# A change to a kernel

A Trainium2 kernel in Tile for eight cores. Each change is traced through the code before it is run; then its result is given, and at the end why.

## The inputs

From the reference program:

~~~python
D_MODEL = 1024
BATCH = 1
SEQ = 256
DEPTH = 2
N_A_LAYERS = DEPTH // 2
N_B_LAYERS = DEPTH - N_A_LAYERS
N_DENSE = (DEPTH + 1) // 2
N_MOE = DEPTH // 2
HGRN_HEADS = 8
HGRN_HEAD_DIM = D_MODEL // HGRN_HEADS
HGRN_CHUNK = 64
NSA_HEADS = 16
NSA_KV_HEADS = 4
NSA_HPG = NSA_HEADS // NSA_KV_HEADS
NSA_HEAD_DIM = D_MODEL // NSA_HEADS
N_BRANCH = 3
CMP_BLOCK = 32
CMP_STRIDE = 16
CMP_HIDDEN = 256
SLC_BLOCK = 64
SLC_TOP = 16
WINDOW = 512
Q_BLOCK = 128
REL_BUCKETS = 32
REL_MAX_DIST = 2048
FFN_DIM = 2816
N_EXPERTS = 8
TOP_K = 2
EXPERT_DIM = 3584
NORM_EPS = 1e-6
NEG_INF = -1e30
FORCE_BONUS = 1e4
kernel_name = "hybrid_hgrn2_nsa_yoco_moe"
_drawn_inputs = setup_float32
def setup_float32(seed: int = 0) -> dict:
    key = jax.random.key(0)
    ks = jax.random.split(key, 32)
    f32 = jnp.float32
    H, dh, G = NSA_HEADS, NSA_HEAD_DIM, NSA_KV_HEADS
    def nrm(k, shape, fan_in):
        return jax.random.normal(k, shape, f32) * fan_in ** -0.5
    def gain(k, shape):
        return 1.0 + 0.02 * jax.random.normal(k, shape, f32)
    return {
        'x': jax.random.normal(ks[0], (BATCH, SEQ, D_MODEL), f32),
        'norm_mix_g': gain(ks[1], (DEPTH, D_MODEL)),
        'norm_ffn_g': gain(ks[2], (DEPTH, D_MODEL)),
        'a_w_in': nrm(ks[3], (N_A_LAYERS, D_MODEL, 4 * D_MODEL), D_MODEL),
        'a_w_out': nrm(ks[4], (N_A_LAYERS, D_MODEL, D_MODEL), D_MODEL),
        'a_onorm_g': gain(ks[5], (N_A_LAYERS, HGRN_HEAD_DIM)),
        'lb_param': 0.1 * jax.random.normal(ks[6], (DEPTH, D_MODEL), f32),
        'kv_norm_g': gain(ks[7], (D_MODEL,)),
        'w_kv': nrm(ks[8], (D_MODEL, N_BRANCH * 2 * G * dh), D_MODEL),
        'k_norm_g': gain(ks[9], (N_BRANCH, dh)),
        'cmp_pos_k': 0.02 * jax.random.normal(ks[10], (CMP_BLOCK, dh), f32),
        'cmp_w1_k': nrm(ks[11], (CMP_BLOCK * dh, CMP_HIDDEN), CMP_BLOCK * dh),
        'cmp_w2_k': nrm(ks[12], (CMP_HIDDEN, dh), CMP_HIDDEN),
        'cmp_pos_v': 0.02 * jax.random.normal(ks[13], (CMP_BLOCK, dh), f32),
        'cmp_w1_v': nrm(ks[14], (CMP_BLOCK * dh, CMP_HIDDEN), CMP_BLOCK * dh),
        'cmp_w2_v': nrm(ks[15], (CMP_HIDDEN, dh), CMP_HIDDEN),
        'b_w_in': nrm(ks[16], (N_B_LAYERS, D_MODEL, H * dh + N_BRANCH * H), D_MODEL),
        'b_w_out': nrm(ks[17], (N_B_LAYERS, H * dh, D_MODEL), H * dh),
        'b_qnorm_g': gain(ks[18], (N_B_LAYERS, dh)),
        'rel_bias': 0.2 * jax.random.normal(ks[19], (REL_BUCKETS, H), f32),
        'ffn_w_gu': nrm(ks[20], (N_DENSE, D_MODEL, 2 * FFN_DIM), D_MODEL),
        'ffn_w_down': nrm(ks[21], (N_DENSE, FFN_DIM, D_MODEL), FFN_DIM),
        'moe_router': nrm(ks[22], (N_MOE, D_MODEL, N_EXPERTS), D_MODEL),
        'moe_w_gu': nrm(ks[23], (N_MOE, N_EXPERTS, D_MODEL, 2 * EXPERT_DIM), D_MODEL),
        'moe_w_down': nrm(ks[24], (N_MOE, N_EXPERTS, EXPERT_DIM, D_MODEL), EXPERT_DIM),
    }
def setup_float32(seed=0):
    import zlib
    import numpy as np
    out = dict(_drawn_inputs(seed))
    spreads = {}
    factors = {'kv_norm_g': 5.87,
     'k_norm_g': 4.062,
     'cmp_pos_k': 22.76,
     'cmp_pos_v': 35.645,
     'b_qnorm_g': 3.703}
    for name, (base, spread) in spreads.items():
        noise = np.random.default_rng([zlib.crc32(name.encode()), seed]).standard_normal(out[name].shape)
        drawn = base * np.exp(spread * noise) if base else spread * noise
        out[name] = __import__('jax').numpy.asarray(drawn.astype(out[name].dtype))
    for name, factor in factors.items():
        out[name] = (out[name] * factor).astype(out[name].dtype)
    return out
def setup_inputs():
    return {k: jnp.asarray(v).astype(jnp.bfloat16) for k, v in setup_float32(0).items()}
~~~

## The kernel

This version passes the check below. Parts that the changes do not touch are left out, as marked.

~~~python
import math
from contextlib import ExitStack
import numpy as np
import ml_dtypes
import concourse.bass as bass
from concourse import mybir
AF = mybir.ActivationFunctionType
OP = mybir.AluOpType
AX = mybir.AxisListType
BF = mybir.dt.bfloat16
F32 = mybir.dt.float32
F16 = mybir.dt.float16
I32 = mybir.dt.int32
G8 = [list(range(8))]
LEVELS = [128, 64, 32, 16, 8, 4, 2, 1]
EPS = 1e-6
NEG = -1e30
ALLC = ("core_a", "core_b", "hbm")
def input_shard_spec():
    return {
        "ffn_w_down": (None, ALLC, None),
        "moe_router": (None, ALLC, None),
# ... lines 23 to 33 left out
def _np_consts():
# ... lines 35 to 51 left out
    cm = (q >= 16 * n + 31).astype(np.float32).reshape(128, 30)
    return small, ob.astype(bf), cm.astype(bf)
class _K:
    pass
def kernel(tc, ins, outs):
# ... lines 57 to 63 left out
    V, A, P, T, S = nc.vector, nc.scalar, nc.gpsimd, nc.tensor, nc.sync
    ET = mybir.EngineType
    SYNC = mybir.DependencyInfo(mybir.DependencyClass.Sync, mybir.DependencyReason.DATA)
    def gather8(dst, src):
        with tc.collective(replica_groups=G8, shared_outs=[dst], sems=1) as cc:
            (recv,) = cc.sems
            inc = cc.remote_dma_broadcast_einops(dst, src, remote_sem=recv, repeat="R p f -> S p R f")
            cc.wait_inc(recv, inc, acquire=[dst])
    def alltoall8(dst, src):
        with tc.collective(replica_groups=G8, shared_outs=[dst], sems=1) as cc:
            (recv,) = cc.sems
            inc = cc.remote_dma_broadcast_einops(dst, src, remote_sem=recv, rearrange="R p S f -> S p R f")
            cc.wait_inc(recv, inc, acquire=[dst])
    def after(d, i):
        tc.add_manual_dep(d.ins, i.ins.name, SYNC, reason="pace")
    bigs = []
    def paced(d, depth=3):
        if len(bigs) >= depth:
            after(d, bigs[-depth])
        bigs.append(d)
        return d
    def fl(ap):
        return ap.rearrange("p a b -> p (a b)")
    class Carve:
        def __init__(self, t, n):
            self.t, self.n, self.o = t, n, 0
        def get(self, n, dt=F32, parts=128):
            w = n * (2 if dt == F32 else 1)
            w = (w + 15) // 16 * 16
            assert self.o + w <= self.n, (self.o, w, self.n)
            v = self.t[0:parts, self.o:self.o + w]
            self.o += w
            if dt == F32:
                v = v.bitcast(F32)
            elif dt == F16:
                v = v.bitcast(F16)
            return v[:, 0:n]
    es = ExitStack()
    pp = es.enter_context(tc.sbuf_pool(name="pp", bufs=1))
    dp = es.enter_context(tc.tile_pool(name="dp", bufs=1, space=bass.MemoryType.DRAM))
    ps = es.enter_context(tc.psum_pool(name="ps", bufs=7))
    pw = es.enter_context(tc.psum_pool(name="pw", bufs=1))
    es.enter_context(tc.manual_schedule(engines={ET.PE, ET.Activation, ET.DVE, ET.SP}))
    SZ = {"gu": 8192, "wd": 4096, "am": 7168, "xg": 2048}
    def block(tag, name):
        n = SZ[tag[:2]]
        return Carve(pp.tile([128, n], BF, name=name, tag=tag), n)
    def bank(name, dt=F32):
        return ps.tile([128, 512 if dt == F32 else 1024], dt, name=name, tag="ps")
    gu_src = ins["moe_w_gu"][0, 0].rearrange("(k p) (u n) -> p k u n", p=128, u=2)
    wd_src = ins["moe_w_down"][0, 0].rearrange("(n p) d -> p n d", p=128)
    guc = [None] * 7
    wdc = [None] * 7
    SPLIT = {(1, 1): ((0, 2), (2, 5), (5, 8)), (4, 1): ((0, 1), (1, 3), (3, 6), (6, 8))}
    gul = [[] for _ in range(7)]
    def load_gu(c):
        guc[c] = pp.tile([128, 8, 2, 512], BF, name=f"gu{c}", tag=f"gu{c}")
        for h in range(2):
            for k0, k1 in SPLIT.get((c, h), ((0, 3), (3, 6), (6, 8))):
                gul[c].append(S.dma_start(out=guc[c][:, k0:k1, h, :], in_=gu_src[:, k0:k1, h, c * 512:(c + 1) * 512]))
                paced(gul[c][-1])
    CA = 768
    def load_wd(c):
        wdc[c] = pp.tile([128, 4, 1024], BF, name=f"wd{c}", tag=f"wd{c}")
        for hh in range(2):
            paced(S.dma_start(out=wdc[c][:, hh * 2:hh * 2 + 2, 0:CA], in_=wd_src[:, c * 4 + hh * 2:c * 4 + hh * 2 + 2, 0:CA]))
    def load_wd2(c):
        paced(S.dma_start(out=wdc[c][:, :, CA:1024], in_=wd_src[:, c * 4:c * 4 + 4, CA:1024]), 4)
    def table(n):
        A.preload_act_table_set(n)
    LNEXP, SILU = "natural_log_exp_and_others", "silu_and_others"
    zr = pp.tile([128, 512], BF, name="zr")
    wbank = pw.tile([128, 512], F32, name="wbank")
    def warm(n):
        for _ in range(n):
            T.matmul(wbank[:], zr[:, 0:128], zr[:], start=True, stop=True)
    cs = pp.tile([128, 384], BF, name="cs")
    ih = pp.tile([128, 128], F16, name="ih")
    ident, anti, sl8 = cs[:, 0:128], cs[:, 128:256], cs[:, 256:384]
    tril = sl8
    gRa = pp.tile([10, 128], BF, name="gRa")
    gTa = pp.tile([128, 10], F32, name="gTa")
    onr = pp.tile([1, 128], BF, name="onr")
    onT = pp.tile([128, 1], F32, name="onT")
    gRb = pp.tile([30, 128], BF, name="gRb")
    gTb = pp.tile([128, 30], F32, name="gTb")
    h2s = pp.tile([128, 2, 128], F32, name="h2s")
    h2T = pp.tile([128, 256], F32, name="h2T")
    ones = pp.tile([128, 128], BF, name="ones")
    onesm = pp.tile([128, 128], BF, name="onesm")
    onesf = pp.tile([128, 128], F32, name="onesf")
    wo = pp.tile([128, 8, 128], BF, name="wo")
    wr = pp.tile([128, 8], BF, name="wr")
    wrf = pp.tile([128, 8], F32, name="wrf")
    epsc = pp.tile([128, 1], F32, name="epsc")
# ... lines 159 to 183 left out
    H = b1.get(768, BF).rearrange("p (h n) -> p h n", h=2)
# ... lines 185 to 189 left out
    w1 = pp.tile([128, 2, 8, 256], BF, name="w1", tag="gu6")
    A.dma_start(out=cs[:], in_=d_small[:, :])
    S.dma_start(out=x, in_=ins["x"][0].rearrange("(j p) d -> p j d", p=128))
    A.dma_start(out=gRa[0:8, :], in_=ins["norm_mix_g"][0:1, :].rearrange("l (k d) -> (l k) d", d=128))
    A.dma_start(out=gRa[8:10, :], in_=ins["lb_param"][:, :])
    win_src = ins["a_w_in"][0].rearrange("(k p) (f n) -> p k f n", p=128, f=4)
    def load_win(f):
        S.dma_start(out=win[:, :, f, :], in_=win_src[:, :, f, bass.ds(pid * 128, 128)])
    def load_grb(lo, hi, src, c0=0, c1=128):
        S.dma_start(out=gRb[lo:hi, c0:c1], in_=src)
# ... lines 200 to 211 left out
    for u in range(2):
        paced(S.dma_start(out=wgu[:, :, u, :], in_=fgu[:, :, u, bass.ds(pid * 352, 352)]))
        if u == 0:
            load_grb(16, 17, ins["b_qnorm_g"][:, :], 64, 128)
            load_grb(17, 20, ins["k_norm_g"][:, :], 0, 64)
        else:
            load_grb(17, 20, ins["k_norm_g"][:, :], 64, 128)
            S.dma_start(out=ob, in_=d_ob[:, :])
# ... lines 220 to 223 left out
    scrd = dp.tile([2, 512], BF, name="scrd")
# ... lines 225 to 230 left out
    paced(S.dma_start(out=wq[:, :, 0:6], in_=bsrc[:, :, bass.ds(1024 + pid * 6, 6)]), 4)
    for i, s in enumerate(("k", "v")):
        S.dma_start(out=posr[i * 8:(i + 1) * 8, :], in_=ins["cmp_pos_" + s][:, :].rearrange("(a b) d -> a (b d)", b=2))
        S.dma_start(out=w2[:, i], in_=ins["cmp_w2_" + s][:, :].rearrange("(a p) n -> p a n", p=128))
    S.dma_start(out=cm, in_=d_cm[:, :].rearrange("p (j n) -> p j n", j=2))
    for i, s in enumerate(("k", "v")):
        for hh in range(2):
            paced(S.dma_start(out=w1[:, i, hh * 4:hh * 4 + 4], in_=ins["cmp_w1_" + s][hh * 512:(hh + 1) * 512, :].rearrange("(a p) n -> p a n", p=128)), 4)
# ... lines 239 to 247 left out
    iot32 = pp.tile([128, 256], F32, name="iot32", tag="xg")
    iot = pp.tile([128, 256], F16, name="iot")
# ... lines 250 to 253 left out
    def rstd_from_ss(dst, src, n):
        A.activation(dst, src, AF.Ln, scale=1.0 / n, bias=epsc[0:dst.shape[0], :])
        A.activation(dst, dst, AF.Exp, scale=-0.5)
    def rstd_tok(dst, ag, lo):
        V.tensor_reduce(dst, ag[:, :, lo // 2:lo // 2 + 2].rearrange("p r j -> p j r"), AX.X, OP.add)
        rstd_from_ss(dst, dst, 1024)
    def rstd_row(dst, r, dg, nm):
        for j in range(2):
            V.tensor_scalar(dg[:, j, :], ident, r[:, j:j + 1], None, OP.mult)
        pr = bank("pr" + nm)
        T.matmul(pr[:, 0:256], onesf[:], fl(dg), start=True, stop=True)
        A.copy(dst, pr[:, 0:256])
    P.tensor_copy(iot[:], iot32[:])
    for lv in range(2, 8):
# ... lines 268 to 270 left out
        P.tensor_scalar(bv[:, :, 0, :], sv[:, :, 0, :], -float(lv), None, OP.is_lt)
        P.tensor_scalar(bv[:, :, 1, :], sv[:, :, 1, :], float(lv), None, OP.is_gt)
    P.tensor_copy(xs, x[:, :, bass.ds(pid * 128, 128)])
    ssx = pp.tile([128, 2], F32, name="ssx")
    rsx = pp.tile([128, 2], F32, name="rsx")
    scr, scr2 = t4.get(1024, BF), t4.get(1024, BF)
    A.activation(scr, x[:, 0, :], AF.Square, accum_out=ssx[:, 0:1])
    V.tensor_tensor_reduce(scr2, x[:, 1, :], x[:, 1, :], 1.0, 0.0, OP.mult, OP.add, ssx[:, 1:2])
    pg = bank("pg", BF)
    T.transpose(pg[:, 0:10], gRa[:], cs[0:10, 0:10])
    V.tensor_copy(gTa[:], pg[:, 0:10])
    rstd_from_ss(rsx[:], ssx[:], 1024)
    lbc = pp.tile([128, 4], F32, name="lbc")
# ... lines 284 to 288 left out
    for j in range(2):
        V.tensor_scalar(dgx[:, j, :], ident, rsx[:, j:j + 1], None, OP.mult)
    for kk in range(4):
        pt = bank(f"pt{kk}", BF)
        for k2 in range(2):
            k = kk * 2 + k2
            for j in range(2):
                T.transpose(pt[:, k2 * 256 + j * 128:k2 * 256 + j * 128 + 128], x[:, j, k * 128:(k + 1) * 128], ident)
        for k2 in range(2):
            k = kk * 2 + k2
            if kk % 2 == 0:
                A.activation(xT[:, k, :], pt[:, k2 * 256:k2 * 256 + 256], AF.Copy, scale=gTa[:, k:k + 1])
            else:
                V.tensor_scalar(xT[:, k, :], pt[:, k2 * 256:k2 * 256 + 256], gTa[:, k:k + 1], None, OP.mult)
    prx = bank("prx")
    T.matmul(prx[:, 0:256], onesf[:], fl(dgx), start=True, stop=True)
    A.copy(rbx, prx[:, 0:256])
    V.tensor_copy(ih[:], ident)
    V.tensor_scalar(lbc[:, 0:1], lbc[:, 0:1], 1.0, None, OP.add)
    V.reciprocal(lbc[:, 0:1], lbc[:, 0:1])
    V.tensor_scalar(lbc[:, 1:2], lbc[:, 0:1], -1.0, 1.0, OP.mult, OP.add)
    V.tensor_scalar(lbc[:, 2:3], lbc[:, 0:1], 1.0, -1.0, OP.mult, OP.add)
    def proj_dim(name, f):
        p_ = bank(name)
        for k in range(8):
            T.matmul(p_[:, 0:256], win[:, k, f, :], xT[:, k, :], start=(k == 0), stop=(k == 7))
        return p_
    fs, ex, L1, L2, sig = (t0.get(256) for _ in range(5))
    t7 = block("xg", "t7")
    QK = t7.get(512, F16).rearrange("p (a t) -> p a t", a=2)
# ... lines 319 to 325 left out
    A.activation(ex, fs, AF.Exp, scale=-1.0)
    A.activation(L2, ex, AF.Ln, scale=lbc[:, 0:1], bias=one1)
    A.activation(L1, ex, AF.Ln, bias=one1)
    for lv in range(3, 9):
        V.tensor_scalar(big[:, 8 + lv, :], sl8, float(lv), None, OP.is_equal)
    V.tensor_scalar(big[:, 0, :], sl8, 0.0, None, OP.is_lt)
    V.tensor_scalar(big[:, 1, :], sl8, 0.0, None, OP.is_gt)
    V.tensor_scalar(big[:, 2, 0:64], sl8[:, 0:64], -1.0, None, OP.is_lt)
    V.tensor_scalar(big[:, 2, 64:128], sl8[:, 64:128], 1.0, None, OP.is_gt)
    V.tensor_tensor(lfT, L2, L1, OP.subtract)
    pq = proj_dim("pq", 0)
# ... lines 337 to 341 left out
    for j in range(2):
        T.transpose(plf[:, j * 128:(j + 1) * 128], lfT[:, j * 128:(j + 1) * 128], ih[:])
    V.tensor_copy(fl(lfh), plf[:, 0:256])
    A.activation(sig, L1, AF.Exp, scale=-1.0)
    V.tensor_tensor(QK[:, 1, :], pq[:, 0:256], rbx, OP.mult)
    V.tensor_scalar(QK[:, 0, :], sig, lbc[:, 2:3], lbc[:, 1:2], OP.mult, OP.add)
    bE = block("am", "bE")
    E = bE.get(2048, F16).rearrange("p (l t) -> p l t", l=8)
    M = bE.get(2048, F16).rearrange("p (l t) -> p l t", l=8)
    Am = bE.get(2048, F16).rearrange("p (l j s) -> p l j s", l=8, j=2)
    P.memset(Am[:, 0:2], 0.0)
    P.tensor_scalar(tril, sl8, 0.0, None, OP.is_gt)
    for lp in range(4):
        pd = bank(f"pd{lp}")
        for l2 in range(2):
            lv = lp * 2 + l2
            for j in range(2):
                c = big[:, j, :] if lv == 0 else big[:, lv + 1, :]
                T.matmul(pd[:, l2 * 256 + j * 128:l2 * 256 + (j + 1) * 128], lfh[:, j, :], c, start=True, stop=True)
        A.activation(fl(E[:, lp * 2:lp * 2 + 2, :]), pd[:], AF.Exp)
        for l2 in range(2):
            lv = lp * 2 + l2
            m = LEVELS[lv]
            qsrc = bass.AP(QK.tensor, QK.offset, [list(QK.ap[0]), [2 * m, 128 // m], [256 + m, 2], [1, m]])
            ev = E[:, lv, :].rearrange("p (n h m) -> p n h m", h=2, m=m)
            mv = M[:, lv, :].rearrange("p (n h m) -> p n h m", h=2, m=m)
            V.tensor_tensor(mv, ev, qsrc, OP.mult)
    for j in range(2):
        A.activation(vv[:, j, :], pv[:, j * 128:(j + 1) * 128], AF.Copy, scale=rsx[:, j:j + 1])
    pgt = proj_dim("pgt", 3)
    gm, sg = t0.get(256), fs
# ... lines 373 to 391 left out
    A.activation(ex, sg, AF.Exp, scale=-1.0)
    A.activation(L1, ex, AF.Ln, bias=one1)
    A.activation(L1, L1, AF.Exp, scale=-1.0)
    for lp in range(1, 4):
        pa = bank(f"pa{lp}")
        for l2 in range(2):
            lv = lp * 2 + l2 + 1
            for j in range(2):
                o = pa[:, l2 * 256 + j * 128:l2 * 256 + (j + 1) * 128]
                js = slice(j * 128, (j + 1) * 128)
                if lv < 8:
                    T.matmul(o, M[:, lv, js], M[:, lv, js], start=True, stop=True)
                else:
                    T.matmul(o, QK[:, 0, js], QK[:, 1, js], start=True, stop=True)
        V.tensor_tensor(
# ... lines 407 to 409 left out
    po = bank("po")
    T.matmul(po[:, 128:256], vv[:, 0, :], A0, start=True, stop=False, skip_group_check=True)
    for lv in range(8):
        for j in range(2):
            T.matmul(po[:, j * 128:(j + 1) * 128], vv[:, j, :], Am[:, lv, j, :], start=False, stop=(lv == 7), skip_group_check=True)
    pgb = bank("pgb", BF)
    T.transpose(pgb[:, 0:30], gRb[:], cs[0:30, 0:30])
# ... lines 417 to 426 left out
    A.activation(ors, ors, AF.Exp, scale=-0.5)
    A.copy(rrow, prr[0:2, :])
    oT = pp.tile([128, 256], F16, name="oT", tag="oo")
    V.tensor_tensor(oT[:], ors, sg, OP.mult)
    ag1 = pp.tile([128, 8, 256], F16, name="ag1", tag="wd4")
# ... lines 432 to 440 left out
    for j in range(2):
        T.transpose(pxs[:, j * 128:(j + 1) * 128], xs[:, j, :], ident)
    V.tensor_copy(xsT, pxs[:, 0:256])
    qg = pp.tile([128, 3], F32, name="qg")
    V.tensor_scalar(qg[:], gTb[:, 17:20], gTb[:, 16:17], 0.125, OP.mult, OP.mult)
    def fold():
        for k in range(8):
            kg, mg = gTb[:, 8 + k:9 + k], gTb[:, 22 + k:23 + k]
            A.activation(wB[:, k, 0:134], wq[:, k, :], AF.Copy, scale=mg)
            V.tensor_scalar(wC[:, k], wkv[:, k, 0:2, :], kg, None, OP.mult)
            V.tensor_scalar(wB[:, k, 134:390].rearrange("p (v b d) -> p v b d", v=2, b=2), wkv[:, k, 2:6, :].rearrange("p (b v) d -> p v b d", b=2), kg, None, OP.mult)
# ... lines 452 to 454 left out
    pay2f = pp.tile([128, 130], F32, name="pay2", tag="pay")
    pay2 = pay2f[:].bitcast(F16)
    V.tensor_tensor(h1T, ph[:, 0:256], xsT, OP.add)
    V.tensor_scalar(pay2[:, 0:256], h1T, gTb[:, 20:21], None, OP.mult)
    ph2 = bank("ph2")
    for j in range(2):
        for k in range(8):
            T.matmul(ph2[:, j * 128:(j + 1) * 128], ag1[:, k, j * 128:(j + 1) * 128], wao[:, k, :], start=(k == 0), stop=(k == 7))
    V.tensor_tensor(h1s, ph2[:, 0:256].rearrange("p (j d) -> p j d", j=2), xs, OP.add)
    sq2 = pp.tile([128, 2, 128], BF, name="sq2")
    def partial_ss(src, dst):
        A.activation(sq2[:, 0, :], src[:, 0, :], AF.Square, accum_out=dst[:, 0:1])
        return V.tensor_tensor_reduce(sq2[:, 1, :], src[:, 1, :], src[:, 1, :], 1.0, 0.0, OP.mult, OP.add, dst[:, 1:2])
    after(bigs[14], partial_ss(h1s, pay2f[:, 128:130]))
    ag2f = pp.tile([128, 8, 130], F32, name="ag2", tag="agf")
# ... lines 470 to 474 left out
    r1 = pp.tile([128, 2], F32, name="r1")
# ... lines 476 to 480 left out
    HS = [128, 128, 96]
    gss = [bF.get(512).rearrange("p (u t) -> p u t", u=2) for _ in range(3)]
    sls = [bF.get(256) for _ in range(3)]
    for j in range(2):
        V.tensor_scalar(dg1[:, j, :], ident, r1[:, j:j + 1], None, OP.mult)
    pgus = []
    for n in range(3):
# ... lines 488 to 505 left out
    a2a = pp.tile([128, 8, 256], F16, name="a2a", tag="wd4")
# ... lines 507 to 514 left out
    for i in range(4):
        j, h = i // 2, i % 2
        src = pys[i][:].rearrange("p (s d) -> p s d", s=4)
        a2l = (V.tensor_copy if h else A.copy)(a2v[:, h, :, j, :], src)
    after(gul[1][1], a2l)
    rcv = pp.tile([128, 8, 256], F16, name="rcv", tag="xg")
# ... lines 521 to 530 left out
    posb = pp.tile([128, 4], F32, name="posb")
    A.copy(posb[:], pb[:, 0:4])
    ph3 = bank("ph3")
    for j in range(2):
        for r in range(8):
            T.matmul(ph3[:, j * 128:(j + 1) * 128], rcv[:, r, j * 128:(j + 1) * 128], ident, start=(r == 0), stop=(r == 7))
    pay3f = pp.tile([128, 130], F32, name="pay3", tag="pay")
    pay3 = pay3f[:].bitcast(F16)
    V.tensor_tensor(h2T[:], ph3[:, 0:256], h1T, OP.add)
    A.copy(pay3[:, 0:256], h2T[:])
    ph4 = bank("ph4")
    for r in range(8):
        T.matmul(ph4[:, 0:256], ident, rcv[:, r, :], start=(r == 0), stop=(r == 7))
    V.tensor_tensor(h2s[:], ph4[:, 0:256].rearrange("p (j d) -> p j d", j=2), h1s, OP.add)
    after(gul[1][5], partial_ss(h2s, pay3f[:, 128:130]))
    ag3f = pp.tile([128, 8, 130], F32, name="ag3", tag="agf")
# ... lines 547 to 555 left out
    for k in range(8):
        T.transpose(pwt[k // 4][:, (k % 4) * 128:(k % 4 + 1) * 128], wo[:, k, :], ident)
    A.copy(woT[:, 0:512], pwt[0][:, 0:512])
    V.tensor_copy(woT[:, 512:1024], pwt[1][:, 0:512])
# ... lines 560 to 568 left out
    r2 = pp.tile([128, 2], F32, name="r2")
    rstd_tok(r2[:], ag3f, 256)
    r2q = pp.tile([128, 2], F32, name="r2q")
# ... lines 572 to 580 left out
    gat = pp.tile([128, 2, 6], F32, name="gat")
    fac = pp.tile([128, 2, 4], F32, name="fac")
    qn = bN.get(768, F16).rearrange("p (j a d) -> p j a d", j=2, a=6)
    pj = [None, None]
    def proj(j):
        pj[j] = bank(f"pj{j}")
        for k in range(8):
            T.matmul(pj[j][:, 0:390], ag3[:, k, j * 128:(j + 1) * 128], wB[:, k, :], start=(k == 0), stop=(k == 7))
# ... lines 589 to 592 left out
    for j in range(2):
        src = pjc[:, j * 128:(j + 1) * 128].rearrange("p (i d) -> p i d", i=2).unsqueeze(2).to_broadcast([128, 2, 2, 64])
        if j:
            V.tensor_scalar(kvd[:, j], src, r2[:, j:j + 1], None, OP.mult)
        else:
            A.activation(kvd[:, j], src, AF.Copy, scale=r2[:, j:j + 1])
    for i in range(2):
        for j in range(2):
            T.transpose(kvT[:, i * 256 + j * 128:i * 256 + (j + 1) * 128], kvd[:, j, i].rearrange("p a b -> p (a b)"), ih[:])
    kvv = kvT[:, 0:512].rearrange("p (i t) -> p i t", i=2)
    V.tensor_copy(kv0[0:64, :, 1:241], kvv[0:64, :, bass.ds(par, 240)])
# ... lines 604 to 611 left out
    def gates(j):
        V.tensor_scalar(gat[:, j, :], pj[j][:, 0:6], r2[:, j:j + 1], -40.0, OP.mult, OP.max)
    for j in range(2):
        A.activation(fl(sqj[j]), pj[j][:, 6:262], AF.Square)
        A.activation(vs[:, j, :], pj[j][:, 262:390], AF.Copy, scale=r2[:, j:j + 1])
    V.tensor_reduce(fac[:, 0, :], sqj[0], AX.X, OP.add)
    V.tensor_reduce(fac[:, 1, :], sqj[1], AX.X, OP.add)
    cpart = bN.get(60, F16)
    cpi = V.tensor_tensor(cpart.rearrange("p (a n) -> p a n", a=4), phd[:, 0:60].rearrange("p (a n) -> p a n", a=4), posb[:].unsqueeze(2).to_broadcast([128, 4, 15]), OP.add)
    after(gul[5][5], cpi)
    agc = pp.tile([128, 8, 60], F16, name="agc", tag="xg")
# ... lines 623 to 631 left out
    for b in range(2):
        A.activation(qn[:, 1, b, :], pj[1][:, 6 + 64 * b:70 + 64 * b], AF.Copy, scale=fac[:, 1, b:b + 1])
    for b in range(2):
        A.activation(qn[:, 1, 2 + 2 * b:4 + 2 * b, :], pj[1][:, 134 + 64 * b:198 + 64 * b].unsqueeze(1).to_broadcast([128, 2, 64]), AF.Copy, scale=fac[:, 1, 2 + b:3 + b])
    gates(1)
    sc = {}
    for h in range(2):
        for b in range(2):
            sc[h * 2 + b] = s_ = bank(f"sc{h}{b}")
            T.matmul(s_[:, 0:128], anti, H[:, h, 128:256], start=True, stop=False, skip_group_check=True)
            T.matmul(s_[:, 128:384], anti, H[:, h, 0:256], start=False, stop=False, skip_group_check=True)
    warm(5)
    pT = bank("pT", F16)
    pT0 = bank("pT0", F16)
    for i in range(3):
        for j in range(2):
            T.transpose((pT if i else pT0)[:, i * 256 + j * 128:i * 256 + (j + 1) * 128], qn[:, j, 2 * i:2 * i + 2, :].rearrange("p a b -> p (a b)"), ih[:])
    qT = bN.get(768, F16).rearrange("p (i t) -> p i t", i=3)
    kcT = bN.get(15, F16)
# ... lines 651 to 656 left out
    grp = (pid // 2) * 2
    V.tensor_tensor(cx.rearrange("p a n -> p (a n)").unsqueeze(1), agc[:, bass.ds(grp, 1), :], agc[:, bass.ds(grp + 1, 1), :], OP.add)
    V.tensor_tensor(cy, cx, cx, OP.mult)
    V.tensor_scalar(cy, cy, 0.044715, 1.0, OP.mult, OP.add)
    nm = pp.tile([128, 4, 2], F32, name="nm")
    sm = pp.tile([128, 6, 2], F32, name="sm")
    rs = pp.tile([128, 6, 2], F32, name="rs")
    Pb = b0.get(1536, F16).rearrange("p (i t) -> p i t", i=4)
    PT = bN.get(1536, F16).rearrange("p (i t) -> p i t", i=4)
# ... lines 666 to 668 left out
    nmc = pp.tile([128, 4], F32, name="nmc")
    warm(2)
    for h in range(2):
        hp = slice(h * 64, (h + 1) * 64)
        for b in range(2):
            s_ = sc[h * 2 + b]
            T.matmul(s_[:, 0:128], qT[hp, 0, 0:128], qT[hp, 1 + b, 0:128], start=False, stop=True, skip_group_check=True)
            T.matmul(s_[:, 128:384], qT[hp, 0, 128:256], qT[hp, 1 + b, :], start=False, stop=True, skip_group_check=True)
    SL = (slice(0, 128), slice(128, 384))
    g3 = gat[:].rearrange("p j (h b) -> p h b j", h=2)
    def maxes(i):
        for j in (1, 0):
            V.tensor_reduce(nm[:, i, j:j + 1], sc[i][:, SL[j]], AX.X, OP.max, negate=True)
    def exps(i):
        for j in (1, 0):
            A.activation(Pb[:, i, SL[j]], sc[i][:, SL[j]], AF.Exp, bias=nm[:, i, j:j + 1], accum_out=sm[:, i, j:j + 1])
    def scale(h):
        i = slice(h * 2, h * 2 + 2)
        V.tensor_tensor(rs[:, i, :], sm[:, i, :], g3[:, h, 1:3, :], OP.mult)
        V.reciprocal(rs[:, i, :], rs[:, i, :])
        for i in (h * 2, h * 2 + 1):
            for j in range(2):
                V.tensor_scalar(Pb[:, i, SL[j]], Pb[:, i, SL[j]], rs[:, i, j:j + 1], None, OP.mult)
    def max1(i, j):
        V.tensor_reduce(nm[:, i, j:j + 1], sc[i][:, SL[j]], AX.X, OP.max, negate=True)
    def exp1(i, j):
        A.activation(Pb[:, i, SL[j]], sc[i][:, SL[j]], AF.Exp, bias=nm[:, i, j:j + 1], accum_out=sm[:, i, j:j + 1])
# ... lines 696 to 700 left out
    A.activation(cy, cy, AF.Exp, scale=-2.0 * 0.7978845608028654)
    A.activation(cy, cy, AF.Ln, bias=one1)
    A.activation(cy, cy, AF.Exp, scale=-1.0)
# ... lines 704 to 714 left out
    for h in range(2):
        for j in range(2):
            T.matmul(scc[h][:, j * 15:15 + j * 15], anti, H[:, h, 31 + 128 * (1 - j):31 + 128 * (1 - j) + 225:16], start=(j == 0), stop=False, skip_group_check=True)
    pkt = pT0[:, 512:1024]
    ksq = bN.get(64, F32, 15)
# ... lines 720 to 727 left out
    warm(3)
    T.transpose(pkt[:, 0:15], fl(kcn), ih[0:15, 0:15])
    exps(2)
    maxes(3)
    V.tensor_scalar(kcT, pkt[:, 0:15], qg[:, 0:1], None, OP.mult)
    V.tensor_scalar(gat[:], gat[:], 1.0, None, OP.add)
    for h in range(2):
        hp = slice(h * 64, (h + 1) * 64)
        for j in range(2):
            T.matmul(scc[h][:, j * 15:15 + j * 15], qT[hp, 0, j * 128:(j + 1) * 128], kcT[hp, :], start=False, stop=True, skip_group_check=True)
    warm(2)
    scale(0)
# ... lines 740 to 749 left out
    scale(1)
    V.tensor_reduce(smc, cp, AX.X, OP.add)
    V.tensor_tensor(cp.rearrange("p (h j) n -> p h j n", h=2), cp.rearrange("p (h j) n -> p h j n", h=2), cm.unsqueeze(1).to_broadcast([128, 2, 2, 15]), OP.mult)
    V.tensor_tensor(rs[:, 4:6, :], sm[:, 4:6, :], g3[:, :, 0, :], OP.mult)
# ... lines 754 to 756 left out
    def tr(i):
        for q in range(3):
            T.transpose(ptps[i // 2][:, (i % 2) * 384 + q * 128:(i % 2) * 384 + (q + 1) * 128], Pb[:, i, q * 128:(q + 1) * 128], ih[:])
    poa = bank("poa")
    def pvs(h):
        o = poa[h * 64:(h + 1) * 64, :]
        for b in range(2):
            i = h * 2 + b
            T.matmul(o[:, 0:256], vs[:, 0, b * 64:(b + 1) * 64], PT[:, i, 0:256], start=(b == 0), stop=False, skip_group_check=True)
            T.matmul(o[:, 128:256], vs[:, 1, b * 64:(b + 1) * 64], PT[:, i, 256:384], start=False, stop=False, skip_group_check=True)
    tr(0)
    tr(1)
# ... lines 769 to 774 left out
    for i in range(4):
        T.transpose(pct[0:15, i * 128:(i + 1) * 128], cpb[:, i, :], ih[:])
    A.copy(cT, pct[0:15, 0:512])
    pvs(0)
    pvs(1)
    for h in range(2):
        T.matmul(poa[h * 64:(h + 1) * 64, 0:256], vc, cT[:, h * 256:(h + 1) * 256], start=False, stop=True, skip_group_check=True)
    oB = pp.tile([128, 256], F16, name="oB", tag="oo")
    after(gul[4][0], V.tensor_copy(oB[:], poa[:, 0:256]))
    ag4 = pp.tile([128, 8, 256], F16, name="ag4", tag="xg")
    gather8(ag4[:], oB[:])
    prt = bank("prt")
    for j in range(2):
        T.matmul(prt[:, j * 8:(j + 1) * 8], h2T[:, j * 128:(j + 1) * 128], wrf[:], start=(j == 0), stop=False, skip_group_check=True)
    warm(7)
    for c in (6, 5):
        load_wd(c)
    pay5f = pp.tile([128, 146], F32, name="pay5", tag="pay")
# ... lines 793 to 797 left out
    for j in range(2):
        for k in range(8):
            T.matmul(prt[:, j * 8:(j + 1) * 8], ag4[:, k, j * 128:(j + 1) * 128], wpr[:, k, :], start=False, stop=(k == 7), skip_group_check=True)
    V.tensor_tensor(h2s[:], pq2[:, 0:256].rearrange("p (j d) -> p j d", j=2), h2s[:], OP.add)
    partial_ss(h2s, pay5f[:, 144:146])
    after(gul[4][4], A.copy(pay5[:, 0:128], h2s[:, 0, :]))
    V.tensor_copy(pay5[:, 128:256], h2s[:, 1, :])
    V.tensor_copy(pay5f[:, 128:144], prt[:, 0:16])
    ag5f = pp.tile([128, 8, 146], F32, name="ag5", tag="agf")
# ... lines 807 to 812 left out
    warm(4)
    pgu_ = [bank(f"mg{i}") for i in range(3)]
    py_ = [bank(f"my{i}") for i in range(4)]
    for t_ in pgu_ + py_:
        T.matmul(t_[:], zr[:, 0:128], zr[:], start=True, stop=True)
    warm(6)
    pk = pgu_[0]
    r3 = pp.tile([128, 2], F32, name="r3")
    lg = pp.tile([128, 2, 8], F32, name="lg")
    top = pp.tile([128, 2, 8], F32, name="top")
    le = pp.tile([128, 2], F32, name="le")
    sel = pp.tile([128, 2], BF, name="sel")
    isf = pp.tile([128, 2], F32, name="isf")
    cnt = pp.tile([128, 4], I32, name="cnt")
    posn = pp.tile([128, 2], F32, name="posn")
    th = pp.tile([128, 2], F32, name="th")
    wt = pp.tile([128, 2], F32, name="wt")
    Sg = pp.tile([128, 2, 256], BF, name="Sg")
    Sw = pp.tile([128, 2, 256], F16, name="Sw")
    GT = pp.tile([128, 2, 256], F16, name="GT")
    V.tensor_reduce(lg[:].rearrange("p a b -> p (a b)"), ag5f[:, :, 128:144].rearrange("p r e -> p e r"), AX.X, OP.add)
    for j in range(2):
        V.max(top[:, j, :], lg[:, j, :])
    V.tensor_tensor(sel[:].unsqueeze(2), lg[:, :, bass.ds(pid, 1)], top[:, :, 1:2], OP.is_ge)
    V.tensor_reduce(r3[:], ag5f[:, :, 144:146].rearrange("p r j -> p j r"), AX.X, OP.add)
    rstd_from_ss(r3[:], r3[:], 1024)
    table(SILU)
    T.matmul(pk[:, 0:1], tril, sel[:, 0:1], start=True, stop=True)
    T.matmul(pk[:, 1:2], tril, sel[:, 1:2], start=True, stop=False)
    T.matmul(pk[:, 1:2], ones[:], sel[:, 0:1], start=False, stop=True)
    T.matmul(pk[:, 2:3], ones[:], sel[:, 0:1], start=True, stop=False)
    T.matmul(pk[:, 2:3], ones[:], sel[:, 1:2], start=False, stop=True)
    V.tensor_scalar(cnt[:, 0:1], pk[:, 2:3], 1.0, None, OP.max)
    warm(4)
    V.tensor_tensor(posn[:], pk[:, 0:2], sel[:], OP.mult)
    for j in range(2):
        V.tensor_scalar(Sg[:, j, :], iot[:], posn[:, j:j + 1], r3[:, j:j + 1], OP.is_equal, OP.mult)
    def shape_reg(c, mx, E=T, two=False):
        creg = E.value_load(cnt[0:1, c:c + 1], min_val=1, max_val=mx)
        out_ = [E.shape_register(c + i * 4) for i in range(2 if two else 1)]
        E.move_shape(out_, [[(1, creg)], [(1, creg), (256, 2)]][:len(out_)])
        return out_ if two else out_[0]
    sh = shape_reg(0, 256)
    shV, shV2 = shape_reg(0, 256, V, True)
    shS, shS2 = shape_reg(0, 256, A, True)
    xg = pp.tile([128, 8, 256], BF, name="xg", tag="xg")
    a5 = ag5[:, :, 0:256].rearrange("p r (j d) -> p r j d", j=2)
    for dp_ in range(4):
        for d in (dp_ * 2, dp_ * 2 + 1):
            o = py_[dp_][:, (d % 2) * 256:(d % 2) * 256 + 256]
            for j in range(2):
                T.matmul(o.shape_from_register(sh), a5[:, d, j, :], Sg[:, j, :].shape_from_register(sh), start=(j == 0), stop=(j == 1))
        for d in (dp_ * 2, dp_ * 2 + 1):
            o = py_[dp_][:, (d % 2) * 256:(d % 2) * 256 + 256]
            if dp_ % 2:
                A.activation(xg[:, d, :].shape_from_register(shS), o.shape_from_register(shS), AF.Copy, scale=gTb[:, d:d + 1])
            else:
                V.tensor_scalar(xg[:, d, :].shape_from_register(shV), o.shape_from_register(shV), gTb[:, d:d + 1], None, OP.mult)
    am = pp.tile([128, 28, 256], BF, name="am", tag="am")
    wops = [
        lambda: V.tensor_copy(le[:].unsqueeze(2), lg[:, :, bass.ds(pid, 1)]),
        lambda: V.tensor_tensor(th[:], top[:, :, 0], top[:, :, 1], OP.subtract),
        lambda: V.tensor_tensor(isf[:], le[:], top[:, :, 0], OP.is_ge),
        lambda: V.tensor_tensor(th[:], th[:], r3[:], OP.mult),
        lambda: A.activation(th[:], th[:], AF.Tanh, scale=0.5 / 64),
        lambda: V.scalar_tensor_tensor(wt[:], isf[:], -0.5, th[:], OP.add, OP.mult),
        lambda: V.tensor_scalar(wt[:], wt[:], 0.5, None, OP.add),
    ] + [
        lambda j=j: V.tensor_scalar(Sw[:, j, :], iot[:], posn[:, j:j + 1], wt[:, j:j + 1], OP.is_equal, OP.mult) for j in range(2)
    ] + [
        lambda: V.tensor_scalar(cnt[:, 1:2], cnt[:, 0:1], 128.0, 383.0, OP.is_gt, OP.mult),
        lambda: V.tensor_scalar(cnt[:, 2:3], cnt[:, 0:1], 128.0, 255.0, OP.is_gt, OP.mult),
        lambda: V.tensor_scalar(cnt[:, 1:3], cnt[:, 1:3], 1.0, None, OP.add),
    ]
    GO = [c * 4 + i for c in (0, 1, 5, 2, 3, 4, 6) for i in range(4)]
    DC = (6, 5, 4, 3, 2, 1, 0)
    for ni, n in enumerate(GO):
        b = pgu_[ni % 3]
        w = guc[n // 4]
        for u in range(2):
            for k in range(8):
                T.matmul(b[:, u * 256:(u + 1) * 256].shape_from_register(sh), w[:, k, u, (n % 4) * 128:(n % 4 + 1) * 128], xg[:, k, :].shape_from_register(sh), start=(k == 0), stop=(k == 7))
        sl = pp.tile([128, 256], F32, name="msl", bufs=2)
        A.activation(sl[:], b[:, 0:256], AF.Silu)
        V.tensor_tensor(am[:, n, :], sl[:], b[:, 256:512], OP.mult)
        if ni > 1 and wops:
            wops.pop(0)()
    pgt2 = pgu_[1][:].bitcast(F16)
    for c in range(2):
        for j in range(2):
            T.transpose(pgt2[:, c * 256 + j * 128:c * 256 + (j + 1) * 128], Sw[:, j, c * 128:(c + 1) * 128], ih[:])
    V.tensor_copy(fl(GT[:]), pgt2[:, 0:512])
    late = pp.tile([128, 8192], F16, name="late", tag="gu0")
    yT = late[:, 0:1536].rearrange("p (d c) -> p d c", d=6)
    yyA = late[:, 1536:3072].bitcast(BF).rearrange("p (c d) -> p c d", c=2)
    payA = late[:, 3072:4608].rearrange("p (s j q) -> p s j q", s=8, j=2)
    yyB = late[:, 4608:5120].bitcast(BF).rearrange("p (c d) -> p c d", c=2)
    payB = late[:, 5120:5632].rearrange("p (s j q) -> p s j q", s=8, j=2)
    res = late[:, 5888:7936].rearrange("p (j r d) -> p j r d", j=2, r=8)
    yTB = pp.tile([128, 2, 256], F16, name="yTB", tag="oo")
    P.memset(yT, 0.0)
    P.memset(yTB[:], 0.0)
    yB = py_[3]
    for j in range(2):
        A.copy(res[:, j], a5[:, :, j, :])
    def down_a(c):
        for i in range(4):
            for dd in range(6):
                o = py_[dd // 2][:, (dd % 2) * 256:(dd % 2) * 256 + 256]
                T.matmul(o.shape_from_register(sh), wdc[c][:, i, dd * 128:(dd + 1) * 128], am[:, c * 4 + i, :].shape_from_register(sh),
                         start=(c == DC[0] and i == 0 and dd % 2 == 0), stop=(c == DC[-1] and i == 3), skip_group_check=True)
    def down_b(c):
        for i in range(4):
            for dd in range(2):
                T.matmul(yB[:, dd * 256:(dd + 1) * 256].shape_from_register(sh), wdc[c][:, i, CA + dd * 128:CA + (dd + 1) * 128], am[:, c * 4 + i, :].shape_from_register(sh),
                         start=(c == DC[0] and i == 0 and dd == 0), stop=(c == DC[5] and i == 3), skip_group_check=True)
    oslA = pp.tile([128, 192], BF, name="oslA")
    oslB = pp.tile([128, 64], BF, name="oslB")
    rcA = pp.tile([128, 8, 192], F16, name="rcA", tag="gu1")
    rcB = pp.tile([128, 8, 64], F16, name="rcB", tag="gu2")
    odA = pp.tile([128, 2, 768], BF, name="odA", tag="gu5")
    odB = pp.tile([128, 2, 256], BF, name="odB", tag="gu4")
    shA = shape_reg(1, 384)
    shB = shape_reg(2, 256)
    crS = A.value_load(cnt[0:1, 1:2], min_val=1, max_val=384)
    shSA = A.shape_register(8)
    A.move_shape([shSA], [[(1, crS), (384, 2)]])
    crV = V.value_load(cnt[0:1, 2:3], min_val=1, max_val=256)
    shVB = V.shape_register(8)
    V.move_shape([shVB], [[(1, crV)]])
    def total(osl, c0, rc, w, bk, r0=0):
        for r in range(r0, 8):
            T.matmul(bk[:, 0:2 * w], ih[:], rc[:, r, :], start=(r == 0), stop=(r == 7))
        rv = res.rearrange("p j r d -> p j (r d)")[:, :, bass.ds(pid * w + c0, w)]
        V.tensor_tensor(osl[:].rearrange("p (j q) -> p j q", j=2), bk[:, 0:2 * w].rearrange("p (j q) -> p j q", j=2), rv, OP.add)
    def store(c0, w):
        for j in range(2):
            (A if j else S).dma_start(out=out[0, j * 128:(j + 1) * 128, c0:c0 + 8 * w], in_=(odB if c0 else odA)[:, j, :])
    for c in DC:
        down_a(c)
    def two(t, s_):
        return t.shape_from_register(s_)
    def pv2(t):
        return t[:].rearrange("p (a c) -> p a c", a=2)
    V.tensor_scalar(two(yT[:, 0:2, :], shV2), two(pv2(py_[0]), shV2), 1.0, None, OP.mult)
    A.activation(two(yT[:, 2:4, :], shS2), two(pv2(py_[1]), shS2), AF.Copy)
    A.activation(two(yT[:, 4:6, :], shS2), two(pv2(py_[2]), shS2), AF.Copy)
    down_b(DC[0])
    pyts = [pgu_[c][:].bitcast(F16) for c in range(3)]
    for dd in range(6):
        T.transpose(pyts[dd // 3][:, (dd % 3) * 128:(dd % 3 + 1) * 128], yT[:, dd, 0:128], ih[:])
    for dd in range(6):
        T.transpose(pyts[2][:, dd * 128:(dd + 1) * 128], yT[:, dd, 128:256], ih[:])
    V.tensor_copy(yyA[:, 0, 0:384], pyts[0][:, 0:384])
    A.copy(yyA[:, 0, 384:768], pyts[1][:, 0:384])
    h1_ = yyA[:, 1, :].rearrange("p (h d) -> p h d", h=2)
    A.activation(two(h1_, shSA), two(pyts[2][:, 0:768].rearrange("p (h d) -> p h d", h=2), shSA), AF.Copy)
    down_b(DC[1])
    y2 = pgu_[1]
    cb_ = [py_[0], py_[1], py_[2], pgu_[0]]
    def pa_out(j):
        for h in range(2):
            (V.tensor_copy, A.copy)[h](payA[:, h * 4:(h + 1) * 4, j, :], cb_[j * 2 + h][:, 0:384].rearrange("p (s q) -> p s q", s=4))
    with tc.collective(replica_groups=G8, shared_outs=[rcA[:], rcB[:], odA[:], odB[:]], sems=4) as cc:
        s0, s1, s2, s3 = cc.sems
        for j in range(2):
            for h in range(2):
                T.matmul(cb_[j * 2 + h][:, 0:384], GT[:, 0, j * 128:(j + 1) * 128], yyA[:, 0, h * 384:(h + 1) * 384], start=True, stop=False, skip_group_check=True)
                T.matmul(cb_[j * 2 + h][:, 0:384].shape_from_register(shA), GT[:, 1, j * 128:(j + 1) * 128], yyA[:, 1, h * 384:(h + 1) * 384].shape_from_register(shA), start=False, stop=True, skip_group_check=True)
        for c in DC[2:6]:
            down_b(c)
        for i in range(4):
            n = DC[6] * 4 + i
            T.matmul(y2[:, 0:256], am[:, n, 0:128], wdc[DC[6]][:, i, CA:1024], start=(i == 0), stop=False, skip_group_check=True)
            T.matmul(y2[:, 256:512].shape_from_register(shB), am[:, n, 128:256], wdc[DC[6]][:, i, CA:1024].shape_from_register(shB), start=False, stop=False, skip_group_check=True)
        pa_out(0)
        pa_out(1)
        A.activation(two(yTB[:], shS2), two(pv2(yB), shS2), AF.Copy)
        i0 = cc.remote_dma_broadcast_einops(rcA[:], payA.rearrange("p s j q -> p s (j q)"), remote_sem=s0, rearrange="R p S f -> S p R f")
        for c in range(2):
            for dd in range(2):
                T.matmul(y2[:, c * 256 + dd * 128:c * 256 + (dd + 1) * 128], yTB[:, dd, c * 128:(c + 1) * 128], ih[:], start=False, stop=True, skip_group_check=True)
        V.tensor_copy(yyB[:, 0, :], y2[:, 0:256])
        V.tensor_scalar(yyB[:, 1, :].shape_from_register(shVB), y2[:, 256:512].shape_from_register(shVB), 1.0, None, OP.mult)
        cc.wait_inc(s0, i0, acquire=[rcA[:]])
        for r in range(4):
            T.matmul(py_[1][:, 0:192], ih[:], rcA[:, r, :], start=(r == 0), stop=False)
        pb_ = [py_[3], py_[0]]
        for j in range(2):
            T.matmul(pb_[j][:, 0:256], GT[:, 0, j * 128:(j + 1) * 128], yyB[:, 0, :], start=True, stop=False, skip_group_check=True)
        for j in range(2):
            T.matmul(pb_[j][:, 0:256].shape_from_register(shB), GT[:, 1, j * 128:(j + 1) * 128], yyB[:, 1, :].shape_from_register(shB), start=False, stop=True, skip_group_check=True)
        V.tensor_copy(payB[:, :, 0, :], pb_[0][:, 0:256].rearrange("p (s q) -> p s q", s=8))
        A.copy(payB[:, :, 1, :], pb_[1][:, 0:256].rearrange("p (s q) -> p s q", s=8))
# ... lines 1007 to 1011 left out
        cc.wait_inc(s1, i1, acquire=[rcB[:]])
        total(oslB, CA, rcB, 32, pgu_[2])
        i3 = 0
        for j in range(2):
# ... lines 1016 to 1022 left out
~~~

## The check

Each version is built for the chip and then run in the instruction-level simulator with its race detector on. The run must end, and the outputs must be finite and agree with the reference within bounds. A version can fail by a data race, a semaphore race, a deadlock, NaN or inf, wrong values, a read of memory that it has not written, or a refusal by the build. The simulator fills memory that was never written with NaN and refuses most reads of bytes that still belong to an earlier tile. Tile gives a tile its slot at its first write; tiles of one tag take their slots in the order in which the code first writes them, while other ready work may be reordered; a deadlock over slots is found when the kernel is built.

## Change 1, to the kernel above

~~~diff
--- before.py
+++ after.py
@@ -114,7 +114,7 @@
     wd_src = ins["moe_w_down"][0, 0].rearrange("(n p) d -> p n d", p=128)
     guc = [None] * 7
     wdc = [None] * 7
-    SPLIT = {(1, 1): ((0, 2), (2, 5), (5, 8)), (4, 1): ((0, 1), (1, 3), (3, 6), (6, 8))}
+    SPLIT = {(4, 1): ((0, 2), (2, 5), (5, 8))}
     gul = [[] for _ in range(7)]
     def load_gu(c):
         guc[c] = pp.tile([128, 8, 2, 512], BF, name=f"gu{c}", tag=f"gu{c}")
@@ -847,14 +847,19 @@
     V.tensor_tensor(posn[:], pk[:, 0:2], sel[:], OP.mult)
     for j in range(2):
         V.tensor_scalar(Sg[:, j, :], iot[:], posn[:, j:j + 1], r3[:, j:j + 1], OP.is_equal, OP.mult)
-    def shape_reg(c, mx, E=T, two=False):
-        creg = E.value_load(cnt[0:1, c:c + 1], min_val=1, max_val=mx)
-        out_ = [E.shape_register(c + i * 4) for i in range(2 if two else 1)]
-        E.move_shape(out_, [[(1, creg)], [(1, creg), (256, 2)]][:len(out_)])
-        return out_ if two else out_[0]
-    sh = shape_reg(0, 256)
-    shV, shV2 = shape_reg(0, 256, V, True)
-    shS, shS2 = shape_reg(0, 256, A, True)
+    def shape_regs(E, shapes):
+        creg = E.value_load(cnt[0:1, 0:1], min_val=1, max_val=256)
+        second = (creg - 1) // 128
+        regs = [E.shape_register(i) for i in range(len(shapes))]
+        for i, f in enumerate(shapes):
+            E.move_shape([regs[i]], [f(creg, second)])
+        return regs
+    sh, shA, shB, shC = shape_regs(T, [
+        lambda c, s: [(1, c)], lambda c, s: [(1, s * 383 + 1)], lambda c, s: [(1, s * 255 + 1)], lambda c, s: [(1, s * 127 + 1)]])
+    shV, shV2, shVB = shape_regs(V, [
+        lambda c, s: [(1, c)], lambda c, s: [(1, c), (256, 2)], lambda c, s: [(1, s * 255 + 1)]])
+    shS, shS2, shSA = shape_regs(A, [
+        lambda c, s: [(1, c)], lambda c, s: [(1, c), (256, 2)], lambda c, s: [(1, s * 383 + 1)]])
     xg = pp.tile([128, 8, 256], BF, name="xg", tag="xg")
     a5 = ag5[:, :, 0:256].rearrange("p r (j d) -> p r j d", j=2)
     for dp_ in range(4):
@@ -879,10 +884,6 @@
         lambda: V.tensor_scalar(wt[:], wt[:], 0.5, None, OP.add),
     ] + [
         lambda j=j: V.tensor_scalar(Sw[:, j, :], iot[:], posn[:, j:j + 1], wt[:, j:j + 1], OP.is_equal, OP.mult) for j in range(2)
-    ] + [
-        lambda: V.tensor_scalar(cnt[:, 1:2], cnt[:, 0:1], 128.0, 383.0, OP.is_gt, OP.mult),
-        lambda: V.tensor_scalar(cnt[:, 2:3], cnt[:, 0:1], 128.0, 255.0, OP.is_gt, OP.mult),
-        lambda: V.tensor_scalar(cnt[:, 1:3], cnt[:, 1:3], 1.0, None, OP.add),
     ]
     GO = [c * 4 + i for c in (0, 1, 5, 2, 3, 4, 6) for i in range(4)]
     DC = (6, 5, 4, 3, 2, 1, 0)
@@ -932,14 +933,6 @@
     rcB = pp.tile([128, 8, 64], F16, name="rcB", tag="gu2")
     odA = pp.tile([128, 2, 768], BF, name="odA", tag="gu5")
     odB = pp.tile([128, 2, 256], BF, name="odB", tag="gu4")
-    shA = shape_reg(1, 384)
-    shB = shape_reg(2, 256)
-    crS = A.value_load(cnt[0:1, 1:2], min_val=1, max_val=384)
-    shSA = A.shape_register(8)
-    A.move_shape([shSA], [[(1, crS), (384, 2)]])
-    crV = V.value_load(cnt[0:1, 2:3], min_val=1, max_val=256)
-    shVB = V.shape_register(8)
-    V.move_shape([shVB], [[(1, crV)]])
     def total(osl, c0, rc, w, bk, r0=0):
         for r in range(r0, 8):
             T.matmul(bk[:, 0:2 * w], ih[:], rc[:, r, :], start=(r == 0), stop=(r == 7))
@@ -958,15 +951,16 @@
     A.activation(two(yT[:, 2:4, :], shS2), two(pv2(py_[1]), shS2), AF.Copy)
     A.activation(two(yT[:, 4:6, :], shS2), two(pv2(py_[2]), shS2), AF.Copy)
     down_b(DC[0])
-    pyts = [pgu_[c][:].bitcast(F16) for c in range(3)]
+    pyts = [pgu_[c][:].bitcast(F16) for c in range(2)]
     for dd in range(6):
         T.transpose(pyts[dd // 3][:, (dd % 3) * 128:(dd % 3 + 1) * 128], yT[:, dd, 0:128], ih[:])
+    y1 = [pgu_[2], wbank]
     for dd in range(6):
-        T.transpose(pyts[2][:, dd * 128:(dd + 1) * 128], yT[:, dd, 128:256], ih[:])
+        T.matmul(y1[dd // 3][:, (dd % 3) * 128:(dd % 3 + 1) * 128].shape_from_register(shC), yT[:, dd, 128:256], ih[:].shape_from_register(shC), start=(dd % 3 == 0), stop=True, skip_group_check=True)
     V.tensor_copy(yyA[:, 0, 0:384], pyts[0][:, 0:384])
     A.copy(yyA[:, 0, 384:768], pyts[1][:, 0:384])
-    h1_ = yyA[:, 1, :].rearrange("p (h d) -> p h d", h=2)
-    A.activation(two(h1_, shSA), two(pyts[2][:, 0:768].rearrange("p (h d) -> p h d", h=2), shSA), AF.Copy)
+    for h in range(2):
+        A.activation(yyA[:, 1, h * 384:(h + 1) * 384].shape_from_register(shSA), y1[h][:, 0:384].shape_from_register(shSA), AF.Copy)
     down_b(DC[1])
     y2 = pgu_[1]
     cb_ = [py_[0], py_[1], py_[2], pgu_[0]]
~~~

### Trace

**Step 1. Hunks in order.**
- `SPLIT`: the entry `(1, 1)` goes and `(4, 1)` changes from four pieces to three. This touches DMAs into `gu1` and `gu4`, the lists `gul[1]` and `gul[4]`, and the length of `bigs`.
- `shape_reg` becomes `shape_regs`: one `value_load` of `cnt[0:1, 0:1]` per engine, `second = (creg - 1) // 128`, register ids 0 to 3, and a new `shC`.
- `wops` loses three V writes to `cnt[:, 1:3]`.
- The late loads of `cnt` columns 1 and 2 go, with `shSA` and `shVB` of that place.
- The second half of the yT transposes becomes matmuls into `pgu_[2]` and `wbank`; two activations replace one; `pyts` shrinks to two.

**Step 2. Do all pieces of gu1 and gu4 still arrive?** For (1,1) the default is `((0, 3), (3, 6), (6, 8))`, which covers k 0 to 7. For (4,1), `((0, 2), (2, 5), (5, 8))` covers 0 to 7 once each. Every byte that the gate/up matmuls read in `w[:, k, u, ...]` is still written.

**Step 3. Do the list indices survive?** `gul[1]` has 3 + 3 = 6 entries, as before (3 + 3). The printed uses are `gul[1][1]` and `gul[1][5]`, both valid. `gul[4]` drops from 7 to 6, indices 0 to 5; the printed uses are `gul[4][0]` and `gul[4][4]`. `gul[5][5]` is untouched. Lines left out may hold further uses, which cannot be judged.

**Step 4. Can the shifted pacing close a cycle?** `after(gul[4][4], A.copy(pay5[:, 0:128], ...))` holds a DMA until that copy. Entry 4 is now k 2 to 4 instead of k 1 and 2. The copy needs `pq2`, `h2s` and earlier gathers; in the printed lines none of them reads gu4. The first reader of gu4 is the `GO` loop, after gather 5. A held piece therefore waits on something that does not wait on it. `paced` links a DMA to an earlier one only, so one entry fewer cannot make a backward edge. `bigs[14]` is an absolute index: it is tied to `partial_ss(h1s, ...)`, while the gu4 holds come at `oB` and `pay5`, much later. If load_gu(4) follows those entries, index 14 names the same DMA; the load order is left out, so that point stays an inference.

**Step 5. Do the register expressions give the old values?** Formerly column 1 was (cnt > 128) * 383 + 1 and column 2 was (cnt > 128) * 255 + 1. Now for cnt = 1: (0)//128 = 0; cnt = 128: 127//128 = 0; cnt = 129: 128//128 = 1; cnt = 256: 255//128 = 1. So `shA` is 1 or 384, `shB` 1 or 256, `shC` 1 or 128. The clamp `OP.max` with 1.0 keeps creg - 1 from going negative, and `max_val=256` bounds `second` at 1.

**Step 6. Who writes what `value_load` reads?** Only `cnt[0:1, 0:1]` is read, written by `V.tensor_scalar(cnt[:, 0:1], pk[:, 2:3], ...)` before `shape_regs` is called. The three removed wops fed only columns 1 and 2, and every printed reader of those columns is removed too. With 9 wops and 26 pop chances (ni 2 to 27), the rest, `Sw` included, are still issued.

**Step 7. Register ids.** V and A used ids 0, 4 and 8, T used 0, 1 and 2. Now T uses 0 to 3 and V and A 0 to 2. Each is distinct within its engine. Could a two-dimensional shape at id 1 spill into id 2? The printed code treats `shape_register(i)` as a whole shape (T held neighbouring ids), but it never put a two-dimensional one next to another. The Trainium skill does not say, so this remains a residual risk rather than a fault. The names `shA`, `shB`, `shSA` and `shVB` are bound before their first uses, with the same meaning except `shSA`.

**Step 8. The new matmuls, by hand.** For dd = 0, the stationary operand is `yT[:, 0, 128:256]`, fp16, 128 by 128; the moving operand is `ih`, cut to shC columns; the output is `pgu_[2][:, 0:128]` in fp32. The result at [c, n] is yT[n, 0, 128 + c], the transpose. Multiplying by one and adding zeros loses nothing in fp32. dd = 2 ends at column 384 of 512; dd = 3 goes to `wbank[:, 0:128]`, dd = 5 to `wbank[:, 256:384]`. Each output stays in one 2 KiB bank.

**Step 9. Does `start=(dd % 3 == 0)` leave stale sums?** The Trainium skill's PSUM page says that `first_mm` clears the written-bits over the whole bank for the written quadrants, and that a later matmul without it overwrites where the bit is clear. M is 128, so all four quadrants are cleared by dd = 0 and dd = 3. dd = 1, 2, 4 and 5 hit disjoint columns with clear bits and overwrite. The all-ones bits that `warm` left in `wbank` are gone after dd = 3.

**Step 10. Are unwritten columns read?** With cnt at most 128, each matmul writes one column: 0, 128 and 256. The activation reads `y1[h][:, 0:384]` cut to `shSA` = 1, so column 0 alone. With cnt above 128, all 384 are written and read. `yyA[:, 1, h * 384 : ...]` gets 1 or 384 columns, and the cb_ matmul reads the same range under `shA`. The old `shSA` had (384, 2) to reach both halves; the new loop over h reaches them at offsets 0 and 384. Columns of `yT` past the count are zero by `P.memset(yT, 0.0)`, so no NaN enters.

**Step 11. Bank sharing.** `pgu_[2]` was last read for ni = 26 by the Silu and by `V.tensor_tensor(am[...], sl[:], b[:, 256:512], ...)`; both feed `am`, which `down_a` consumes on T before the new matmuls. `wbank` is otherwise only a target of `warm` on T in the printed lines. A reads both banks after T writes; `down_b(DC[1])` writes `py_[3]`, another bank. `pgu_[2]` returns in `total(oslB, ...)`, after yyA has been used in cb_, hence after the A read. Activation from fp32 PSUM to bf16 SBUF is legal.

**Step 12. Weighing.** No printed line yields a fault. The riskiest new access is the read of `y1[1]`, that is `wbank`, with unequal register shapes; `start=(dd % 3 == 0)` together with equal 1/full values of `shC` and `shSA` closes it. Left over are register ids for two-dimensional shapes, the lowering of `// 128` into `move_shape`, and unseen uses of `gul[4]`. The forecast is that this version passes.

Verdict before the run: it passes the check (chance of passing: 84 in 100).

### Result

The version was refused by the build.

~~~text
AssertionError: this matmul with shape_from_register operands is refused. Verified on hardware, with 128 partitions in rhs and in out at tile_position (0, 0): bf16 without a perf_mode; fp8 DoubleRow / DoubleRowSwInterleave without is_transpose. Got perf_mode=None, rhs dtype float16, 128 partitions in rhs and 128 in out at (0, 0), is_transpose=false on TRN2
~~~

## Why change 1 failed

Another version passed the same check. Against the failing version:

~~~diff
--- before.py
+++ after.py
@@ -847,19 +847,12 @@
     V.tensor_tensor(posn[:], pk[:, 0:2], sel[:], OP.mult)
     for j in range(2):
         V.tensor_scalar(Sg[:, j, :], iot[:], posn[:, j:j + 1], r3[:, j:j + 1], OP.is_equal, OP.mult)
-    def shape_regs(E, shapes):
-        creg = E.value_load(cnt[0:1, 0:1], min_val=1, max_val=256)
-        second = (creg - 1) // 128
-        regs = [E.shape_register(i) for i in range(len(shapes))]
-        for i, f in enumerate(shapes):
-            E.move_shape([regs[i]], [f(creg, second)])
-        return regs
-    sh, shA, shB, shC = shape_regs(T, [
-        lambda c, s: [(1, c)], lambda c, s: [(1, s * 383 + 1)], lambda c, s: [(1, s * 255 + 1)], lambda c, s: [(1, s * 127 + 1)]])
-    shV, shV2, shVB = shape_regs(V, [
-        lambda c, s: [(1, c)], lambda c, s: [(1, c), (256, 2)], lambda c, s: [(1, s * 255 + 1)]])
-    shS, shS2, shSA = shape_regs(A, [
-        lambda c, s: [(1, c)], lambda c, s: [(1, c), (256, 2)], lambda c, s: [(1, s * 383 + 1)]])
+    def shape_reg(E, i, *dims):
+        r_ = E.shape_register(i)
+        E.move_shape([r_], [list(dims)])
+        return r_
+    cT_, cV, cA = (E.value_load(cnt[0:1, 0:1], min_val=1, max_val=256) for E in (T, V, A))
+    sh, shV, shS = shape_reg(T, 0, (1, cT_)), shape_reg(V, 0, (1, cV)), shape_reg(A, 0, (1, cA))
     xg = pp.tile([128, 8, 256], BF, name="xg", tag="xg")
     a5 = ag5[:, :, 0:256].rearrange("p r (j d) -> p r j d", j=2)
     for dp_ in range(4):
@@ -896,6 +889,12 @@
         sl = pp.tile([128, 256], F32, name="msl", bufs=2)
         A.activation(sl[:], b[:, 0:256], AF.Silu)
         V.tensor_tensor(am[:, n, :], sl[:], b[:, 256:512], OP.mult)
+        if ni == 3:
+            sT, sV, sA = ((c - 1) // 128 for c in (cT_, cV, cA))
+            shA, shB, shC = (shape_reg(T, 1 + q, (1, sT * (w_ - 1) + 1)) for q, w_ in enumerate((384, 256, 128)))
+        if ni == 12:
+            shV2, shVB = shape_reg(V, 1, (1, cV), (256, 2)), shape_reg(V, 2, (1, sV * 255 + 1))
+            shS2, shSA = shape_reg(A, 1, (1, cA), (256, 2)), shape_reg(A, 2, (1, sA * 383 + 1))
         if ni > 1 and wops:
             wops.pop(0)()
     pgt2 = pgu_[1][:].bitcast(F16)
@@ -956,7 +955,7 @@
         T.transpose(pyts[dd // 3][:, (dd % 3) * 128:(dd % 3 + 1) * 128], yT[:, dd, 0:128], ih[:])
     y1 = [pgu_[2], wbank]
     for dd in range(6):
-        T.matmul(y1[dd // 3][:, (dd % 3) * 128:(dd % 3 + 1) * 128].shape_from_register(shC), yT[:, dd, 128:256], ih[:].shape_from_register(shC), start=(dd % 3 == 0), stop=True, skip_group_check=True)
+        T.matmul(y1[dd // 3][:, (dd % 3) * 128:(dd % 3 + 1) * 128].shape_from_register(shC), yT[:, dd, 128:256], ident.shape_from_register(shC), start=(dd % 3 == 0), stop=True, skip_group_check=True)
     V.tensor_copy(yyA[:, 0, 0:384], pyts[0][:, 0:384])
     A.copy(yyA[:, 0, 384:768], pyts[1][:, 0:384])
     for h in range(2):
~~~

The fault is the operand dtype of one added instruction. The change replaces `T.transpose(pyts[2][...], yT[:, dd, 128:256], ih[:])` with `T.matmul(y1[dd // 3][...].shape_from_register(shC), yT[:, dd, 128:256], ih[:].shape_from_register(shC), ...)`. `ih` is declared `pp.tile([128, 128], F16, name="ih")`, so the rhs is float16.

The rule that decides is in the message: a matmul with register-shaped operands and no `perf_mode` is accepted as bf16 only, given 128 partitions in rhs and in out at tile position (0, 0). The message reports `perf_mode=None`, `rhs dtype float16` and 128 partitions on both sides, so among the accepted conditions without a perf mode it is the dtype that misses. The message names no line; this pair is the only printed register-shaped matmul whose rhs is F16.

The passing kernel kept clear of the rule. Its printed register-shaped rhs operands are `Sg`, `xg`, `am`, `wdc[DC[6]]`, `yyA` and `yyB`, all BF. Its matmuls over `ih` carry no register.

The repair changes the rhs to `ident.shape_from_register(shC)`; `ident` is a slice of `cs`, a BF tile. The instruction then meets the accepted condition, so this is a cure. The other hunks of that diff only change where and when the shape registers are set; they change no matmul operand's dtype. `yT` stays F16 as lhsT, as `GT` does beside `yyA`.

On a chip. The build refuses this version, so no program exists and nothing reaches a chip.

The trace in hindsight. Step 8 went wrong. It named the pair, "the stationary operand is `yT[:, 0, 128:256]`, fp16" and "the moving operand is `ih`, cut to shC columns", then tested only the arithmetic, the bank and the columns. It took for granted that a matmul with a register-cut fp16 moving operand may be built. Step 11 checked legality only for the activation out of PSUM, and Step 12 said that no printed line yields a fault and left over register ids, `// 128` and unseen uses of `gul[4]`. The passing version keeps a two-dimensional shape at id 1 beside id 2 and keeps `// 128`, so neither of those was a fault.

The printed code held a clear sign. Every earlier register-shaped rhs is BF, and `yyA` and `yyB` are even bitcast to BF out of the F16 tile `late`, while `Sw`, `GT` and `ih` are F16 and are never used as a register-shaped rhs. The new line was the first to break that pattern. The exact rule stands only in the message.

A recount of the other numbers (list lengths, the `cnt` cases, columns, wops) finds no further false step.

To carry over. When a transpose or plain matmul is rewritten as a matmul with `shape_from_register`, compare the dtype of its rhs with that of every register-shaped rhs already in the kernel; without a `perf_mode` the build accepts bf16 there, with 128 partitions in rhs and out at tile position (0, 0), and float16 is refused.
